# Final-norm preparation for the lower row tiles, rescheduled within the product loop of the FFN down projection

A Trainium2 kernel in Tile, reviewed for correctness before it was run.

## The reference

~~~python
import numpy as np
import jax
import jax.numpy as jnp
from jax import lax
D_MODEL = 1024
BATCH = 1
SEQ = 1024
DEPTH = 1
NSA_HEADS = 8
NSA_KV_GROUPS = 2
NSA_GROUP = NSA_HEADS // NSA_KV_GROUPS
NSA_HEAD_DIM = 64
ROPE_DIM = NSA_HEAD_DIM // 4
ROPE_THETA = 500000.0
CMP_BLOCK = 32
CMP_STRIDE = 16
CMP_HIDDEN = 256
SLC_BLOCK = 64
SLC_TOPK = 16
WINDOW = 512
Q_BLOCK = 128
RET_HEADS = 4
RET_QK_DIM = 128
RET_V_DIM = 256
RET_CHUNK = 128
RET_ROPE_THETA = 10000.0
D_FF = 2816
CONV_WIDTH = 3
EPS = 1e-6
NEG = -1e30
NSA_Q_W = NSA_HEADS * NSA_HEAD_DIM
NSA_KV_W = NSA_KV_GROUPS * NSA_HEAD_DIM
RET_QK_W = RET_HEADS * RET_QK_DIM
RET_V_W = RET_HEADS * RET_V_DIM
IN_SPLITS = (NSA_Q_W, 6 * NSA_KV_W, 3 * NSA_HEADS, RET_QK_W, RET_QK_W, RET_V_W, RET_V_W, 2 * D_MODEL)
IN_PROJ_W = sum(IN_SPLITS)
kernel_name = 'hybrid_nsa_retention_convffn'
def rms_norm(x, w):
    xf = x.astype(jnp.float32)
    y = xf * lax.rsqrt(jnp.mean(xf * xf, axis=-1, keepdims=True) + EPS)
    return (y * w.astype(jnp.float32)).astype(x.dtype)
def rope(x, rot_dim, theta):
    S = x.shape[1]
    half = rot_dim // 2
    inv = jnp.power(jnp.float32(theta), -jnp.arange(half, dtype=jnp.float32) / half)
    ang = jnp.arange(S, dtype=jnp.float32)[:, None] * inv[None, :]
    cos = jnp.cos(ang)[None, :, None, :]
    sin = jnp.sin(ang)[None, :, None, :]
    xr = x[..., :rot_dim].astype(jnp.float32)
    x1, x2 = xr[..., :half], xr[..., half:]
    rot = jnp.concatenate([x1 * cos - x2 * sin, x1 * sin + x2 * cos], axis=-1).astype(x.dtype)
    return jnp.concatenate([rot, x[..., rot_dim:]], axis=-1)
def masked_softmax(s, mask):
    p = jax.nn.softmax(jnp.where(mask, s, NEG), axis=-1)
    return jnp.where(mask, p, 0.0)
def nsa_attention(q, k_cmp, v_cmp, k_slc, v_slc, k_win, v_win, gates,
                  pe_k, w1_k, w2_k, pe_v, w1_v, w2_v):
    B, S = q.shape[0], q.shape[1]
    H, G, dh = NSA_KV_GROUPS, NSA_GROUP, NSA_HEAD_DIM
    scale = dh ** -0.5
    pos = jnp.arange(S)
    qg = q.reshape(B, S, H, G, dh)
    n_cmp = (S - CMP_BLOCK) // CMP_STRIDE + 1
    cmp_start = np.arange(n_cmp) * CMP_STRIDE
    cmp_idx = cmp_start[:, None] + np.arange(CMP_BLOCK)[None, :]
    def compress(t, pe, w1, w2):
        blk = t[:, cmp_idx] + pe[:, None, :]
        blk = jnp.swapaxes(blk, 2, 3).reshape(B, n_cmp, H, CMP_BLOCK * dh)
        return jax.nn.gelu(blk @ w1) @ w2
    kc = compress(k_cmp, pe_k, w1_k, w2_k)
    vc = compress(v_cmp, pe_v, w1_v, w2_v)
    s_cmp = jnp.einsum('bshgd,bchd->bhgsc', qg, kc).astype(jnp.float32) * scale
    mask_cmp = jnp.asarray(cmp_start + CMP_BLOCK - 1)[None, :] <= pos[:, None]
    p_cmp = masked_softmax(s_cmp, mask_cmp)
    o_cmp = jnp.einsum('bhgsc,bchd->bshgd', p_cmp.astype(vc.dtype), vc)
    n_slc = S // SLC_BLOCK
    slc_start = np.arange(n_slc) * SLC_BLOCK
    overlap = np.clip(np.minimum(cmp_start[:, None] + CMP_BLOCK, slc_start[None, :] + SLC_BLOCK)
                      - np.maximum(cmp_start[:, None], slc_start[None, :]), 0, None) / CMP_BLOCK
    imp = jnp.einsum('bhgsc,cj->bhsj', p_cmp, jnp.asarray(overlap, dtype=jnp.float32))
    cur = (pos // SLC_BLOCK)[:, None]
    jb = jnp.arange(n_slc)[None, :]
    forced = (jb == 0) | (jb == cur) | (jb == cur - 1)
    valid = jb <= cur
    imp = jnp.where(forced, jnp.inf, jnp.where(valid, imp, -jnp.inf))
    top_n = min(SLC_TOPK, n_slc)
    _, sel = lax.top_k(imp, top_n)
    k_blocks = jnp.swapaxes(k_slc.reshape(B, n_slc, SLC_BLOCK, H, dh), 1, 3)
    k_blocks = jnp.swapaxes(k_blocks, 2, 3)
    v_blocks = jnp.swapaxes(jnp.swapaxes(v_slc.reshape(B, n_slc, SLC_BLOCK, H, dh), 1, 3), 2, 3)
    n_q = S // Q_BLOCK
    q_chunks = jnp.moveaxis(qg.reshape(B, n_q, Q_BLOCK, H, G, dh), 1, 0)
    sel_chunks = jnp.moveaxis(sel.reshape(B, H, n_q, Q_BLOCK, top_n), 2, 0)
    pos_chunks = pos.reshape(n_q, Q_BLOCK)
    gather = jax.vmap(jax.vmap(lambda blocks, ix: blocks[ix]))
    def selected_block(args):
        qb, ib, tb = args
        kg = gather(k_blocks, ib)
        vg = gather(v_blocks, ib)
        s = jnp.einsum('bqhgd,bhqnkd->bhgqnk', qb, kg).astype(jnp.float32) * scale
        kpos = ib[..., None] * SLC_BLOCK + jnp.arange(SLC_BLOCK)
        mask = (kpos <= tb[None, None, :, None, None]).reshape(B, H, 1, Q_BLOCK, top_n * SLC_BLOCK)
        p = masked_softmax(s.reshape(B, H, G, Q_BLOCK, top_n * SLC_BLOCK), mask)
        return jnp.einsum('bhgqm,bhqmd->bqhgd', p.astype(vg.dtype),
                          vg.reshape(B, H, Q_BLOCK, top_n * SLC_BLOCK, dh))
    o_slc = lax.map(selected_block, (q_chunks, sel_chunks, pos_chunks))
    o_slc = jnp.moveaxis(o_slc, 0, 1).reshape(B, S, H, G, dh)
    kw = jnp.pad(k_win, ((0, 0), (WINDOW, 0), (0, 0), (0, 0)))
    vw = jnp.pad(v_win, ((0, 0), (WINDOW, 0), (0, 0), (0, 0)))
    band_len = Q_BLOCK + WINDOW
    band = np.arange(n_q)[:, None] * Q_BLOCK + np.arange(band_len)[None, :]
    kb = kw[:, band]
    vb = vw[:, band]
    qb = qg.reshape(B, n_q, Q_BLOCK, H, G, dh)
    s_win = jnp.einsum('bnqhgd,bnkhd->bnhgqk', qb, kb).astype(jnp.float32) * scale
    qi = np.arange(Q_BLOCK)[:, None]
    ki = np.arange(band_len)[None, :]
    k_abs = np.arange(n_q)[:, None, None] * Q_BLOCK + ki[None] - WINDOW
    win_mask = ((ki > qi) & (ki <= qi + WINDOW))[None] & (k_abs >= 0)
    p_win = masked_softmax(s_win, jnp.asarray(win_mask)[None, :, None, None])
    o_win = jnp.einsum('bnhgqk,bnkhd->bnqhgd', p_win.astype(vb.dtype), vb).reshape(B, S, H, G, dh)
    g = gates.reshape(B, S, H, G, 3)
    o = g[..., 0:1] * o_cmp + g[..., 1:2] * o_slc + g[..., 2:3] * o_win
    return o.reshape(B, S, NSA_HEADS * dh)
def retention(q, k, v):
    B, S, H, dk = q.shape
    dv = v.shape[-1]
    C = RET_CHUNK
    n = S // C
    f32 = jnp.float32
    q = rope(q, dk, RET_ROPE_THETA).astype(f32)
    k = rope(k, dk, RET_ROPE_THETA).astype(f32) * (dk ** -0.5)
    v = v.astype(f32)
    log_gamma = jnp.log1p(-jnp.exp2(-5.0 - jnp.arange(H, dtype=f32)))
    idx = jnp.arange(C, dtype=f32)
    diff = idx[:, None] - idx[None, :]
    decay_in = jnp.where(diff >= 0, jnp.exp(log_gamma[:, None, None] * jnp.maximum(diff, 0.0)), 0.0)
    q_decay = jnp.exp(log_gamma[None, :] * (idx[:, None] + 1.0))
    k_decay = jnp.exp(log_gamma[None, :] * (C - 1.0 - idx[:, None]))
    chunk_decay = jnp.exp(log_gamma * C)
    qc = q.reshape(B, n, C, H, dk)
    kc = k.reshape(B, n, C, H, dk)
    vc = v.reshape(B, n, C, H, dv)
    scores = jnp.einsum('bnihd,bnjhd->bnhij', qc, kc) * decay_in
    o_inner = jnp.einsum('bnhij,bnjhe->bnihe', scores, vc)
    def step(state, xs):
        qn, kn, vn = xs
        cross = jnp.einsum('bihd,bhde->bihe', qn, state) * q_decay[None, :, :, None]
        state = state * chunk_decay[None, :, None, None] + jnp.einsum(
            'bjhd,bjhe->bhde', kn * k_decay[None, :, :, None], vn)
        return state, cross
    state0 = jnp.zeros((B, H, dk, dv), f32)
    _, o_cross = lax.scan(step, state0, (jnp.moveaxis(qc, 1, 0), jnp.moveaxis(kc, 1, 0), jnp.moveaxis(vc, 1, 0)))
    o = o_inner + jnp.moveaxis(o_cross, 0, 1)
    return o.reshape(B, S, H, dv)
def head_group_norm(o, w):
    mean = jnp.mean(o, axis=-1, keepdims=True)
    var = jnp.mean(jnp.square(o - mean), axis=-1, keepdims=True)
    return (o - mean) * lax.rsqrt(var + EPS) * w.astype(jnp.float32)
def causal_dwconv(u, w, b):
    S = u.shape[1]
    up = jnp.pad(u, ((0, 0), (CONV_WIDTH - 1, 0), (0, 0)))
    y = b
    for j in range(CONV_WIDTH):
        y = y + w[j] * up[:, j:j + S]
    return y
def setup_inputs(seed: int = 0) -> dict:
    key = jax.random.key(seed)
    ks = jax.random.split(key, 20)
    f32 = jnp.float32
    L = DEPTH
    def nrm(k, shape, fan_in):
        return jax.random.normal(k, shape, f32) * (fan_in ** -0.5)
    def gain(k, shape):
        return 1.0 + 0.02 * jax.random.normal(k, shape, f32)
    return {
        'x': jax.random.normal(ks[0], (BATCH, SEQ, D_MODEL), f32),
        'norm_mix_w': gain(ks[1], (L, D_MODEL)),
        'w_in': nrm(ks[2], (L, D_MODEL, IN_PROJ_W), D_MODEL),
        'cmp_pe_k': 0.02 * jax.random.normal(ks[3], (L, CMP_BLOCK, NSA_HEAD_DIM), f32),
        'cmp_w1_k': nrm(ks[4], (L, CMP_BLOCK * NSA_HEAD_DIM, CMP_HIDDEN), CMP_BLOCK * NSA_HEAD_DIM),
        'cmp_w2_k': nrm(ks[5], (L, CMP_HIDDEN, NSA_HEAD_DIM), CMP_HIDDEN),
        'cmp_pe_v': 0.02 * jax.random.normal(ks[6], (L, CMP_BLOCK, NSA_HEAD_DIM), f32),
        'cmp_w1_v': nrm(ks[7], (L, CMP_BLOCK * NSA_HEAD_DIM, CMP_HIDDEN), CMP_BLOCK * NSA_HEAD_DIM),
        'cmp_w2_v': nrm(ks[8], (L, CMP_HIDDEN, NSA_HEAD_DIM), CMP_HIDDEN),
        'w_nsa_branch': nrm(ks[9], (L, NSA_Q_W, D_MODEL), NSA_Q_W),
        'ret_gn_w': gain(ks[10], (L, RET_HEADS, RET_V_DIM)),
        'w_ret_branch': nrm(ks[11], (L, RET_V_W, D_MODEL), RET_V_W),
        'w_mix_out': nrm(ks[12], (L, D_MODEL, D_MODEL), D_MODEL),
        'norm_ffn_w': gain(ks[13], (L, D_MODEL)),
        'w_ffn_up': nrm(ks[14], (L, D_MODEL, 2 * D_FF), D_MODEL),
        'ffn_conv_w': nrm(ks[15], (L, CONV_WIDTH, 2 * D_FF), CONV_WIDTH),
        'ffn_conv_b': 0.01 * jax.random.normal(ks[16], (L, 2 * D_FF), f32),
        'w_ffn_down': nrm(ks[17], (L, D_FF, D_MODEL), D_FF),
        'norm_final_w': gain(ks[18], (D_MODEL,)),
    }
def reference(x, norm_mix_w, w_in, cmp_pe_k, cmp_w1_k, cmp_w2_k, cmp_pe_v, cmp_w1_v, cmp_w2_v,
              w_nsa_branch, ret_gn_w, w_ret_branch, w_mix_out, norm_ffn_w, w_ffn_up, ffn_conv_w,
              ffn_conv_b, w_ffn_down, norm_final_w):
    B, S, _ = x.shape
    split_at = [int(v) for v in np.cumsum(IN_SPLITS)[:-1]]
    for layer in range(DEPTH):
        h = rms_norm(x, norm_mix_w[layer])
        proj = h @ w_in[layer]
        q_nsa, kv_nsa, g_nsa, q_ret, k_ret, v_ret, g_ret, g_merge = jnp.split(proj, split_at, axis=-1)
        q_nsa = rope(q_nsa.reshape(B, S, NSA_HEADS, NSA_HEAD_DIM), ROPE_DIM, ROPE_THETA)
        kv = kv_nsa.reshape(B, S, 6, NSA_KV_GROUPS, NSA_HEAD_DIM)
        k_cmp, v_cmp = kv[:, :, 0], kv[:, :, 1]
        k_slc = rope(kv[:, :, 2], ROPE_DIM, ROPE_THETA)
        v_slc = kv[:, :, 3]
        k_win = rope(kv[:, :, 4], ROPE_DIM, ROPE_THETA)
        v_win = kv[:, :, 5]
        nsa_gates = jax.nn.sigmoid(g_nsa.reshape(B, S, NSA_HEADS, 3))
        o_a = nsa_attention(q_nsa, k_cmp, v_cmp, k_slc, v_slc, k_win, v_win, nsa_gates,
                            cmp_pe_k[layer], cmp_w1_k[layer], cmp_w2_k[layer],
                            cmp_pe_v[layer], cmp_w1_v[layer], cmp_w2_v[layer])
        y_a = o_a @ w_nsa_branch[layer]
        o_r = retention(q_ret.reshape(B, S, RET_HEADS, RET_QK_DIM),
                        k_ret.reshape(B, S, RET_HEADS, RET_QK_DIM),
                        v_ret.reshape(B, S, RET_HEADS, RET_V_DIM))
        o_r = head_group_norm(o_r, ret_gn_w[layer]) * jax.nn.silu(
            g_ret.reshape(B, S, RET_HEADS, RET_V_DIM).astype(jnp.float32))
        y_b = o_r.astype(x.dtype).reshape(B, S, RET_V_W) @ w_ret_branch[layer]
        gate_a, gate_b = jnp.split(jax.nn.sigmoid(g_merge), 2, axis=-1)
        x = x + (gate_a * y_a + gate_b * y_b) @ w_mix_out[layer]
        h = rms_norm(x, norm_ffn_w[layer])
        u = causal_dwconv(h @ w_ffn_up[layer], ffn_conv_w[layer], ffn_conv_b[layer])
        u_gate, u_val = jnp.split(u, 2, axis=-1)
        x = x + (jax.nn.silu(u_gate) * u_val) @ w_ffn_down[layer]
    return rms_norm(x, norm_final_w)
_drawn_inputs = setup_inputs
def setup_inputs(seed=0):
    import zlib
    import numpy as np
    out = dict(_drawn_inputs(seed))
    spreads = {}
    factors = {'norm_mix_w': 3.577,
     'cmp_pe_k': 64.0,
     'cmp_pe_v': 64.0,
     'ret_gn_w': 8.0,
     'norm_ffn_w': 11.746,
     'ffn_conv_b': 24.031,
     'norm_final_w': 8.435}
    for name, (base, spread) in spreads.items():
        noise = np.random.default_rng([zlib.crc32(name.encode()), seed]).standard_normal(out[name].shape)
        drawn = base * np.exp(spread * noise) if base else spread * noise
        out[name] = jnp.asarray(drawn.astype(out[name].dtype))
    for name, factor in factors.items():
        out[name] = (out[name] * factor).astype(out[name].dtype)
    return out
~~~

## The kernel before

This version read memory that it had not written, or went out of bounds:

~~~text
RuntimeError: Attempt to read data for sbuf tensor ss7_13640 (id: 1863) accessed memory that's potentially conflicting with
  - bh11_9441 (line 883, id: 1258)
~~~

Parts that the change does not touch are left out, as marked.

~~~python
import heapq
from contextlib import ExitStack
import numpy as np
import concourse.bass as bass
import concourse.tile as tile
from concourse import mybir
from concourse._compat import with_exitstack
F32 = mybir.dt.float32
F32R = mybir.dt.float32r
BF = mybir.dt.bfloat16
AF = mybir.ActivationFunctionType
OP = mybir.AluOpType
AX = mybir.AxisListType
PSUM = bass.MemoryType.PSUM
P = 128
D = 1024
S = 1024
NT = S // P
KT = D // P
H = 8
G = 2
HG = H // G
DH = 64
ROT = 16
NCMP = 63
RH = 4
DK = 128
DV = 256
DFF = 2816
FT = DFF // P
EPS = 1e-6
C_Q, C_KV, C_GN, C_RQ, C_RK, C_RV, C_RG, C_MG = 0, 512, 1280, 1304, 1816, 2328, 3352, 4376
# ... lines 33 to 64 left out
CHUNK_DECAY = [float(np.exp(np.log1p(-np.exp2(np.float32(-5.0 - h))).astype(np.float32) * np.float32(P)))
               for h in range(RH)]
PE, ACT, DVE, POOL = (mybir.EngineType.PE, mybir.EngineType.Activation, mybir.EngineType.DVE, mybir.EngineType.Pool)
MARG = 0.5
DMA = "dma"
DELAY = {(DMA, ACT): 2.3, (PE, ACT): 0.27, (PE, DVE): 0.2, (ACT, DVE): 0.15, (DVE, ACT): 0.13,
         (ACT, PE): 0.1 + MARG, (DVE, PE): 0.13 + MARG, (POOL, PE): 0.15 + MARG,
         (PE, PE): 0.0, (ACT, ACT): 0.1, (DVE, DVE): 0.13}
class Plan:
# ... lines 74 to 84 left out
    def run(self):
# ... lines 86 to 100 left out
        while todo:
            moved = True
            while moved:
                moved = False
                for e, pool in pools.items():
# ... lines 106 to 108 left out
                    for n in pool:
                        if ready_at[n] <= now + 1e-9 and all(map(self.free, self.steps[n][5])):
                            key = (self.steps[n][2], n)
                            if best is None or key < best[0]:
# ... lines 113 to 138 left out
def hybrid_block(ctx: ExitStack, tc: tile.TileContext, a, c, out):
    nc = tc.nc
    const = ctx.enter_context(tc.tile_pool(name="const", bufs=1))
    wraw = ctx.enter_context(tc.tile_pool(name="wraw", bufs=2))
    wpool = ctx.enter_context(tc.tile_pool(name="wpool", bufs=5))
# ... lines 144 to 150 left out
    class Weights:
# ... lines 152 to 163 left out
        def fetch(self):
            raw = wraw.tile([P, 2, 512], F32, name="wr")
# ... lines 166 to 171 left out
        def high(self):
            hi = self.pools[0].tile([P, 2, 512], F32R, name="wh", tag=self.pools[2])
            nc.scalar.activation(hi[:, :, :self.n], self.raw[len(self.hi)], AF.Copy)
            self.hi.append(hi)
        def low(self):
            lo = self.pools[1].tile([P, 2, 512], F32R, name="wl", tag=self.pools[3])
# ... lines 178 to 183 left out
    ident = const.tile([P, P], F32, name="ident")
    cw = const.tile([P, 4, 2 * FT], F32, name="cw")
    warm = const.tile([P, 1], F32, name="warm")
    nc.vector.memset(warm, 1.0)
    nc.scalar.activation(warm, warm, AF.Sqrt)
    def rstd_steps(pool, v):
        n = v.shape[1]
        s = pool.tile([P, n], F32, name="rs_s", bufs=2)
        nc.scalar.activation(s, v, AF.Sqrt)
        yield
        y = pool.tile([P, n], F32, name="rs_y", bufs=2)
        nc.vector.reciprocal(y, s)
        t = pool.tile([P, n], F32, name="rs_t", bufs=2)
# ... lines 197 to 201 left out
        half = pool.tile([P, n], F32, name="rs_h", bufs=2)
        nc.vector.tensor_scalar(half, y, -0.5, None, op0=OP.mult)
        r = pool.tile([P, n], F32, name="rs_r", bufs=2)
# ... lines 205 to 208 left out
    def mean_square(pool, parts, junk):
        ss = pool.tile([P, len(parts)], F32, name="ss", bufs=2)
# ... lines 211 to 213 left out
        v = pool.tile([P, 1], F32, name="rs_v", bufs=2)
# ... lines 215 to 222 left out
    def transposed_split(psum, src, hi, lo, t, nk=KT, tag="tp"):
        for k in range(0, nk, 4):
            n = min(4, nk - k)
            ps = psum.tile([P, 4, P], F32, name=tag)
# ... lines 227 to 229 left out
    def mm3(ps, stat, mov, nk, first=True, last=True, more=False):
        n = 0
        for kt in range(nk):
            for sp, mp in ((0, 0), (0, 1), (1, 0)):
                nc.tensor.matmul(ps, stat(sp, kt), mov(mp, kt), start=(first and n == 0),
                                 stop=(last and n == 3 * nk - 1), skip_group_check=more)
                n += 1
    qo_stack = ctx.enter_context(ExitStack())
    qo_pool = qo_stack.enter_context(tc.tile_pool(name="qo", bufs=1))
    hpool = ctx.enter_context(ExitStack())
    hp = hpool.enter_context(tc.tile_pool(name="hT", bufs=1))
    hh = hp.tile([P, KT, S], F32R, name="hh")
    hl = hp.tile([P, KT, S], F32R, name="hl")
    hT = (hh, hl)
    dram = ctx.enter_context(tc.tile_pool(name="dram", bufs=1, space=bass.MemoryType.DRAM))
    bigs = ctx.enter_context(ExitStack())
    big = bigs.enter_context(tc.tile_pool(name="big", bufs=8, side="right"))
    qsb = qo_pool.tile([P, NT, H, DH], F32, name="qsb")
    oa = qsb.rearrange("p t h d -> p t (h d)").rearrange("p t (k q) -> p t k q", q=P)
    att = ExitStack()
    kvp = att.enter_context(tc.tile_pool(name="kvp", bufs=1, side="right"))
    kT = {"s": kvp.tile([P, G, 64 + S], F32R, name="kTs"), "w": kvp.tile([P, G, S], F32R, name="kTw")}
    vhl = {b: kvp.tile([P, NT, G, P], F32R, name=f"v{b}") for b in ("s", "w")}
    kcT = kT["s"][:, :, 0:64]
    nc.vector.memset(f32(kcT), 0.0)
    vc = kvp.tile([64, G, P], F32R, name="vc")
    nc.vector.memset(f32(vc), 0.0)
    gates = kvp.tile([P, NT, H, 3], F32, name="gates")
    nsa = ExitStack()
    np_ = nsa.enter_context(tc.tile_pool(name="nsap", bufs=1, side="right"))
    psA = nsa.enter_context(tc.tile_pool(name="psA", bufs=3, space=PSUM))
    kvw = Weights(w_in, 0, KT, [(C_KV, 512)], late=True)
    with tc.tile_pool(name="n1", bufs=2, side="right") as n1:
        gain = n1.tile([P, D], F32, name="gain1", bufs=1)
        for t in range(NT):
            xt = big.tile([P, D], F32, name="big")
# ... lines 266 to 271 left out
            h = big.tile([P, D], F32, name="big")
# ... lines 273 to 280 left out
    def proj(w, n, evac, tag="mm", pool=None, other=iter(()), cuts=(0, KT), keep=0, pairs=False):
        last = NT - 2 if pairs else NT
        for t in range(NT):
            if t <= last:
                ps = [(pool or psA).tile([P, 512], F32, name=tag) for _ in range(2 if t == last else 1)]
# ... lines 286 to 293 left out
    r16 = np_.tile([P, 2, NT, ROT], F32, name="r16")
# ... lines 295 to 297 left out
    def rope16(x, t, n, pool):
# ... lines 299 to 301 left out
        t1 = pool.tile([P, n, ROT], F32, name=f"rt1_{n}", bufs=2)
        t2 = pool.tile([P, n, ROT], F32, name=f"rt2_{n}", bufs=2)
# ... lines 304 to 308 left out
    def k_store(b, t, ps):
        ks = np_.tile([P, G, DH], F32, name="ks", bufs=2)
        nc.scalar.activation(ks, ps, AF.Copy)
        rope16(ks, t, G, np_)
        khl = np_.tile([P, G, 2, DH], F32R, name="khl", bufs=3)
        split(khl[:, :, 0, :], khl[:, :, 1, :], ks)
        def turn():
            pt = psA.tile([P, 4, P], F32, name="tp")
# ... lines 317 to 323 left out
    kvc = np_.tile([P, NT, 2, G, DH], F32, name="kvc")
# ... lines 325 to 336 left out
    stage = big.tile([P, D], F32, name="big")
    nc.sync.dma_start(stage[:, 0:c["masks"].shape[1]], c["masks"])
    masks = kvp.tile([P, 10, P], BF, name="masks")
# ... lines 340 to 342 left out
    mcmp = kvp.tile([P, 8 * NT + 56], BF, name="mcmp")
    nc.gpsimd.tensor_copy(mcmp, stage[:, 2 * P:2 * P + 8 * NT + 56])
    cp = nsa.enter_context(tc.tile_pool(name="cmp", bufs=1, side="right"))
    def compress():
        for i, x in enumerate("kv"):
            w1n, w2n, pen = f"cmp_w1_{x}", f"cmp_w2_{x}", f"cmp_pe_{x}"
            w1 = []
            for j in range(0, 16, 4):
                w1j = big.tile([P, 4, 256], F32, name="w1", tag="big")
                nc.sync.dma_start(w1j, a[w1n][0, j * P:(j + 4) * P].rearrange("(j p) n -> p j n", p=P))
                w1.append(w1j)
            w2 = cp.tile([P, 2, DH], F32, name="w2")
            nc.sync.dma_start(w2, a[w2n][0].rearrange("(j p) n -> p j n", p=P))
            pe = cp.tile([16, P], F32, name="pe")
            nc.sync.dma_start(pe, a[pen][0].rearrange("(j l) d -> j (l d)", l=2))
            pp = psA.tile([P, 4, P], F32, name="cm", bufs=2)
            nc.tensor.transpose(pp[:, 0, :16], pe, ident[:16, :16])
            yield
            peT = cp.tile([P, 16], F32, name="peT")
            nc.vector.tensor_copy(peT, pp[:, 0, :16])
            blk = [big.tile([P, 8, P], F32, name="blk", tag="big") for _ in range(2)]
            for g in range(G):
                k2 = big.tile([P, S], F32, name="k2", tag="big")
                for t0 in range(0, NT, 4):
                    pk = psA.tile([P, 4, P], F32, name="cm", bufs=2)
                    kd = cp.tile([P, 4, 2, DH], F32, name="kdup", bufs=2)
# ... lines 369 to 380 left out
            R = G * NCMP
            ph = psA.tile([P, 512], F32, name="cm", bufs=2)
# ... lines 383 to 387 left out
            xh = cp.tile([P, 256], F32, name="xh")
            nc.scalar.activation(xh[:R], ph[:R, :256], AF.Copy)
            u = cp.tile([P, 256], F32, name="u")
# ... lines 391 to 398 left out
            pt = psA.tile([P, 4, P], F32, name="cm", bufs=2)
            for j in range(2):
                nc.tensor.transpose(pt[:, j, :R], xh[:R, j * P:(j + 1) * P], ident[:R, :R])
            hid = cp.tile([P, 2, R], F32, name="hid")
            nc.vector.tensor_copy(hid, pt[:, :2, :R])
            yield
            if i == 0:
                pc = psA.tile([P, 512], F32, name="cm", bufs=2)
                for j in range(2):
                    nc.tensor.matmul(pc[:R, :DH], hid[:, j, :], w2[:, j, :], start=(j == 0), stop=(j == 1))
                khl = cp.tile([P, 2, DH], F32R, name="kchl")
                split(khl[:R, 0, :], khl[:R, 1, :], pc[:R, :DH])
                yield
                pt = psA.tile([P, 4, P], F32, name="cm", bufs=2)
                nc.tensor.transpose(pt[:, 0, :R], f32(khl[:R]).rearrange("p a d -> p (a d)"), ident[:R, :R])
                nc.scalar.activation(kcT[:, :, 0:NCMP], pt[:, 0, :R].rearrange("p (g c) -> p g c", g=G), AF.Copy)
            else:
                for g in range(G):
                    pc = psA.tile([P, 512], F32, name="cm", bufs=2)
# ... lines 418 to 425 left out
    cval = np_.tile([P, 1], F32, name="cval")
# ... lines 427 to 438 left out
    ap_ = att2.enter_context(tc.tile_pool(name="attn", bufs=2, side="right"))
    psS = att2.enter_context(tc.tile_pool(name="psS", bufs=2, space=PSUM))
    psF = att2.enter_context(tc.tile_pool(name="psF", bufs=1, space=PSUM))
    psB = att2.enter_context(tc.tile_pool(name="psB", bufs=1, space=PSUM))
# ... lines 443 to 447 left out
    gate_d = [dram.tile([P, S], F32, name=f"gate{j}") for j in range(2 * KT)]
# ... lines 449 to 451 left out
    LEAD = 4
    def queries(t, g, rank):
        box = {}
        def copy():
            box["qd"] = ap_.tile([P, HG, 2, DH], F32, name="qd", bufs=1)
            box["h"], box["l"] = (ap_.tile([P, HG, P], F32R, name=x) for x in ("qh", "ql"))
            nc.vector.tensor_copy(box["qd"], qsb[:, t, g * HG:(g + 1) * HG, None, :].to_broadcast([P, HG, 2, DH]))
        def turn():
            box["pq"] = psB.tile([P, HG, P], F32, name="pt", bufs=2)
# ... lines 461 to 471 left out
    def scores(box, wait, t, g, bs, rank, last_pe):
        lo_t = max(0, t - 4) if bs == (2,) else 0
        nk = t + 1 - lo_t if bs != (0,) else 0
        edge = bs == (2,) and t >= 4
        lead = 64 if 0 in bs else 0
        width = max(lead + nk * P, 256) if nk else 64
# ... lines 478 to 487 left out
        for h0 in range(0, HG, nh):
            tl = {}
            def score(h, tl=tl, h0=h0):
                if h == h0:
                    tl["sc"] = psS.tile([P, 1024], F32, name="sc")
                if h == 0:
                    x = ap_.tile([P, 2, 2, HG], F32, name="st", bufs=6)
                    for b in bs:
                        stat["nm", b], stat["w", b] = x[:, 0, min(b, 1)], x[:, 1, min(b, 1)]
                if 0 in bs and h == 0:
                    stat["pc"] = ap_.tile([P, HG * 64], F32, name="prc")
                if nk and h % per == 0:
                    stat["pr", h] = big.tile([P, D], F32, name="big")
# ... lines 501 to 537 left out
            for h in range(h0, h0 + nh):
                take = ["sc"] if h == h0 else []
                if h == 0:
                    take.append("st")
                if 0 in bs and h == 0:
                    take.append("prc")
                if nk and h % per == 0:
                    take.append("prob")
                st.append(plan.step(PE, max(2 * width / 2400, 0.22), rank, lambda h=h, f=score: f(h),
# ... lines 547 to 578 left out
    for t, g in pairs:
# ... lines 580 to 582 left out
        for b in range(3):
            if b not in done:
                both = b == 0 and 64 + (t + 1) * P <= 1024
                made, prev = scores(box, wait, t, g, (0, 1) if both else (b,), j - LEAD, prev)
                done.update(made)
# ... lines 588 to 590 left out
            for k in range(nk):
# ... lines 592 to 594 left out
                def turn(bx=bx, probs=probs, k=order[k], rows=rows):
                    bx["pt"] = psB.tile([P, HG, P], F32, name="pt", bufs=2)
                    for h in range(HG):
                        nc.tensor.transpose(bx["pt"][:rows, h, :], probs[h][:, k * P:k * P + rows], ident)
                def high(bx=bx, rows=rows):
                    bx["h"], bx["l"] = (ap_.tile([P, HG, P], F32R, name=x) for x in ("ph", "pl"))
# ... lines 601 to 603 left out
                def product(part, start, stop, bx=bx, rows=rows, v=v, acc=acc):
                    if start:
                        acc["pv"] = psB.tile([P, HG * P], F32, name="pv")
                    nc.tensor.matmul(acc["pv"], v, bx[part][:rows].rearrange("p h q -> p (h q)"), start=start,
                                     stop=stop)
                head = b == 0
                tail = b == 2 and k == nk - 1
                c0 = plan.step(PE, 0.44, j, turn, ends + [chain], take=["pt"],
                               drop=held if k == nk - 1 else [])
# ... lines 613 to 621 left out
        def shift(acc=acc):
            pvv = acc["pv"].rearrange("p (j two q) -> p j two q", two=2, q=P)
            acc["lo"] = ap_.tile([P, 2, P], F32, name="lo", bufs=1)
# ... lines 625 to 633 left out
    INF = 1e6
    last = None
    held = None
    for ch in range(4):
# ... lines 638 to 645 left out
        for i in range(4):
            for half in range(2):
                fx = {}
                n = 0
                for kt in range(KT):
                    for sp, mp in ((0, 0), (0, 1), (1, 0)):
                        def mul(fx=fx, n=n, kt=kt, sp=sp, mp=mp, i=i, half=half, w=w):
                            if n == 0:
                                fx["ps"] = psF.tile([P, 512], F32, name="fill")
                            nc.tensor.matmul(fx["ps"], w.at(sp, kt, i * P, P),
                                             hT[mp][:, kt, half * 512:half * 512 + 512],
                                             start=(n == 0), stop=(n == 3 * KT - 1))
                        done = i == 3 and half == 1 and n % 6 == 5
                        last = plan.step(PE, 0.216, j * (ch * 8 + i * 2 + half + n / 24) / 32, mul,
                                         [last] + ([conv[kt // 2]] if conv else []),
# ... lines 661 to 663 left out
                def evac(fx=fx, ch=ch, i=i, half=half):
                    sg = ap_.tile([P, 512], F32, name="sg", bufs=1)
# ... lines 666 to 673 left out
    big2 = bigs.enter_context(tc.tile_pool(name="big2", bufs=8, side="right"))
    ret = ExitStack()
    rp = ret.enter_context(tc.tile_pool(name="ret", bufs=1, side="right"))
    psM = ret.enter_context(tc.tile_pool(name="psM", bufs=3, space=PSUM))
    psR = ret.enter_context(tc.tile_pool(name="psR", bufs=2, space=PSUM))
    o_r = [big2.tile([P, D], F32, name="big2") for _ in range(NT)]
    rope = rp.tile([P, 2, NT, DK // 2], F32, name="rope128")
    nc.sync.dma_start(rope, c["rope128"])
    dmask = rp.tile([P, RH, P], F32, name="dmask")
    nc.sync.dma_start(dmask, c["dmask"])
    qdec = rp.tile([P, RH, P], F32, name="qdec")
    nc.sync.dma_start(qdec, c["qdec"])
    kdec = rp.tile([P, RH], F32, name="kdec")
    nc.sync.dma_start(kdec, c["kdec"])
    gnw = big.tile([P, RH * DV], F32, name="big")
# ... lines 689 to 693 left out
    def parts(src, name):
        out = [rp.tile(list(src.shape), F32R, name=f"{name}{i}", bufs=2) for i in range(2)]
        split(*out, src)
        return out
    def mm3h(ps, stat, mov, h, first, last):
        for n, (sp, mp) in enumerate(((0, 0), (0, 1), (1, 0))):
            nc.tensor.matmul(ps[:, h, :], stat[sp][:, h, :], mov[mp][:, h, :], start=(first and n == 0),
                             stop=(last and n == 2))
    ws = [pair_weights(0), pair_weights(1)]
    nxt = next(ws[0])
    for p in range(2):
        heads = range(2 * p, 2 * p + 2)
        qkb = [big.tile([P, 2, 4, DK], F32, name="qk", tag="big") for _ in range(NT // 2)]
        qk = [qkb[t // 2][:, t % 2] for t in range(NT)]
        def evac_qk(t, ps):
# ... lines 709 to 711 left out
            t1 = rp.tile([P, 4, 2, DK // 2], F32, name="t1")
            t2 = rp.tile([P, 4, 2, DK // 2], F32, name="t2")
# ... lines 714 to 722 left out
        stats = rp.tile([P, NT, 2, 6], F32, name="stats")
        mv = rp.tile([P, NT, 2, 2], F32, name="mv")
        state = rp.tile([P, 2, DV], F32, name="state")
        states = []
        ch = [{} for _ in range(NT)]
        def turn(t):
            pt = psR.tile([P, 4, P], F32, name="rt")
            for i in range(4):
                nc.tensor.transpose(pt[:, i, :], qk[t][:, i, :], ident)
            ch[t]["qkT"] = rp.tile([P, 4, P], F32, name="qkT")
            nc.scalar.activation(ch[t]["qkT"], pt, AF.Copy)
        def inner(t):
            qkT = ch[t].pop("qkT")
            pss = psR.tile([P, 2, P], F32, name="pss", bufs=1)
            for h in range(2):
                nc.tensor.matmul(pss[:, h, :], qkT[:, 2 + h, :], qkT[:, h, :], start=True, stop=True)
            f = rp.tile([P, 2, P], F32, name="f", bufs=2)
            nc.vector.tensor_mul(f, pss, dmask[:, 2 * p:2 * p + 2, :])
            ch[t]["sT"] = parts(f, "sT")
            if t:
                f = rp.tile([P, 2, P], F32, name="f", bufs=2)
                nc.vector.tensor_mul(f, qkT[:, 0:2, :], qdec[:, 2 * p:2 * p + 2, :])
                ch[t]["qd"] = parts(f, "qd")
        def values(t, ps):
            v = big.tile([P, 2, 2, DV], F32R, name="v", tag="big")
            split(v[:, 0], v[:, 1], ps.rearrange("p (h e) -> p h e", h=2))
            ch[t]["v"] = (v[:, 0], v[:, 1])
            if t < NT - 1:
                kd = [rp.tile([P, 2, DK], F32R, name=f"kd{i}") for i in range(2)]
# ... lines 752 to 757 left out
        def outer(t):
            po = psR.tile([P, 2, DV], F32, name="po", bufs=1)
# ... lines 760 to 767 left out
            if t < NT - 1:
                pst = psR.tile([P, 2, DV], F32, name="pst", bufs=1)
# ... lines 770 to 777 left out
                both = [rp.tile([P, 2, DV], F32R, name=f"s{i}", tag=f"t{i + 1}") for i in range(2)]
# ... lines 779 to 790 left out
        def finish():
            outer(NT - 1)
            var = rp.tile([P, NT * 2], F32, name="var")
            nc.vector.tensor_scalar(var, mv[:, :, :, 1].rearrange("p t h -> p (t h)"), EPS, None, op0=OP.add)
            norm["rs"] = rstd_of(rp, var)
            norm["nb"] = rp.tile([P, NT * 2], F32, name="nb")
# ... lines 797 to 802 left out
        if p == 1:
            oaT = [[], []]
            for k in range(4):
                for part in range(2):
                    oaT[part].append(big.tile([P, NT, P], F32R, name="oaT", tag="big"))
                split(oaT[0][k], oaT[1][k], oa[:, :, k, :])
        def evac_g(t, ps):
            sg = rp.tile([P, 512], F32, name="t1")
# ... lines 811 to 826 left out
    mp = ms.enter_context(tc.tile_pool(name="map", bufs=1, side="right"))
    pss_ = ExitStack()
    ps2 = pss_.enter_context(tc.tile_pool(name="ps2", bufs=2, space=PSUM))
    ps1 = pss_.enter_context(tc.tile_pool(name="ps1", bufs=4, space=PSUM))
    def gated(j):
        m = mp.tile([P, S], F32, name=f"ma{j % KT}" if j < KT else "gb", bufs=1 if j < KT else 3)
# ... lines 833 to 837 left out
    op_ = ort.enter_context(tc.tile_pool(name="ort", bufs=1))
    orT = tuple(op_.tile([P, KT, S], F32R, name=f"orT{i}") for i in range(2))
    for ch in range(2):
        nx = Weights(w_a, 0, 4, [(512, 512)]) if ch == 0 else Weights(w_b, 0, KT, [(0, 512)])
        for i in range(4):
            m = gated(ch * 4 + i)
            ps = ps2.tile([P, S], F32, name="mm2")
# ... lines 845 to 851 left out
    with ort:
        craw = wraw.tile([P, 2, 512], F32, name="wr").rearrange("p a b -> p (a b)")
# ... lines 854 to 856 left out
        pc = ps1.tile([P, 4, P], F32, name="tp")
# ... lines 858 to 860 left out
        for ch in range(2):
            nx = Weights(w_b, 0, KT, [(512, 512)]) if ch == 0 else Weights(w_mix, 0, KT, [(0, 512)])
            for i in range(4):
                j = ch * 4 + i
                m = gated(KT + j)
                ps = ps2.tile([P, S], F32, name="mm2")
# ... lines 867 to 869 left out
                mhj = big2.tile([P, S], F32R, name="mh", tag="big2")
                mlj = big.tile([P, S], F32R, name="ml", tag="big")
# ... lines 872 to 877 left out
    psX = ctx.enter_context(tc.tile_pool(name="psX", bufs=8, space=PSUM, reuse_waits="tile"))
    def bank():
        return psX.tile([P, 512], F32, name="f")
    ups = ExitStack()
    cbp = ups.enter_context(tc.tile_pool(name="cb", bufs=1))
    bh, bl = ({k: cbp.tile([P, 4, 512], F32R, name=f"{part}{k}") for k in ("11", "21", "22")} for part in ("bh", "bl"))
    x1_d = [[dram.tile([P, 512], F32, name=f"x1_{t}_{n}") for n in range(2)] for t in range(NT)]
    w_dn = a["w_ffn_down"][0]
    mix = ExitStack()
    mx = mix.enter_context(tc.tile_pool(name="mix", bufs=1))
    gain2 = mx.tile([P, D], F32, name="gain2")
# ... lines 889 to 895 left out
    def piece(t, h):
        at = slice((t % 4) * P, (t % 4) * P + P)
        got = []
        for kh in range(2):
            pt = psX.tile([P, 4, P], F32, name="f")
            for i in range(4):
                nc.tensor.transpose(pt[:, i, :], h[kh][:, i * P:(i + 1) * P], ident)
            full = mx.tile([P, 4, P], F32, name="pc", bufs=16)
# ... lines 904 to 919 left out
    for ch in range(2):
        nx = Weights(w_mix, 0, KT, [(512, 512)]) if ch == 0 else None
        pair = []
        for t in range(NT):
            x1[t][ch] = mx.tile([P, 512], F32, name="x1", bufs=9)
# ... lines 925 to 932 left out
            if ch == 1:
                h = [mx.tile([P, 512], F32, name="h", bufs=3) for _ in range(2)]
# ... lines 935 to 946 left out
    tpp = tp.enter_context(tc.tile_pool(name="tp", bufs=1, side="right", reuse_waits="tile"))
    for k in ("t2", "t3", "t1", "t4"):
        bh[k], bl[k] = (tpp.tile([P, 4, 512], F32R, name=f"{part}{k}") for part in ("bh", "bl"))
# ... lines 950 to 958 left out
    cpool = ups.enter_context(tc.tile_pool(name="cp", bufs=9, reuse_waits="tile"))
    c2p = ups.enter_context(tc.tile_pool(name="c2", bufs=12, reuse_waits="tile"))
    def c4():
        return cpool.tile([P, 2, 512], F32, name="c4")
    def c2(dtype=F32):
        return c2p.tile([P, 512], dtype, name="c2")
    act_d = [dram.tile([P, 2, 512], F32, name=f"act{f}") for f in range(FT)]
    HT = FT // 2
    s_d, t_d = ([dram.tile([HT, P, 512], F32, name=f"{x}{i}") for i in range(4)] for x in "st")
    def parts2(src, engine):
        hi = wpool.tile([P, 2, 512], F32R, name="wh")
        lo = wpool.tile([P, 2, 512], F32R, name="wl")
        split(hi, lo, src, engine)
        return hi, lo
    def raw_up(f, i):
        r = wraw.tile([P, 2, 512], F32, name="wr")
# ... lines 975 to 989 left out
        nc.vector.tensor_sub(s2[:, 0], g[:, 0], v[:, 0])
        nc.vector.tensor_sub(s2[:, 1], g[:, 1], s[:, 1])
        p = parts2(s2, nc.vector)
        w["s3"], w["s4"] = ([x[:, i] for x in p] for i in range(2))
        hi, lo = c2(F32R), c2(F32R)
        split(hi, lo, v[:, 1], nc.gpsimd)
        w["a22"] = [hi, lo]
        return w
    def prod(ps, w, k, first=True, last=True):
        mm3(ps, lambda part, kt: w[part][:, kt * P:(kt + 1) * P], lambda part, kt: (bh, bl)[part][k][:, kt, :], 4,
            first, last, not first)
    def conv(src, f):
        y = c4().rearrange("p a b -> p (a b)")
        nc.scalar.activation(y, src, AF.Identity, scale=cw[:, 2, f:f + 1], bias=cw[:, 3, f:f + 1])
        nc.vector.scalar_tensor_tensor(y[:, 1:], src[:, :S - 1], cw[:, 1, f:f + 1], y[:, 1:], op0=OP.mult, op1=OP.add)
        nc.vector.scalar_tensor_tensor(y[:, 2:], src[:, :S - 2], cw[:, 0, f:f + 1], y[:, 2:], op0=OP.mult, op1=OP.add)
        return y
    def start_up(w):
        x = bank()
        prod(x, w["a11"], "11")
        p1 = c2()
        nc.scalar.activation(p1, x, AF.Copy)
        return x, p1
    def up(f, w, begun=None):
        x, p1 = begun or start_up(w)
        y = bank()
        prod(y, w["s2"], "t2")
        u2 = c2()
        nc.vector.tensor_add(u2, y, p1)
        q = bank()
        prod(q, w["s3"], "t3")
        u3 = c2()
        nc.vector.tensor_add(u3, q, u2)
        z = bank()
        prod(z, w["s1"], "t1")
        cg, cv = c4(), c4()
        nc.vector.tensor_add(cv[:, 1], z, u3)
        if not begun:
            prod(x, w["a12"], "21", False, True)
        nc.scalar.activation(cg[:, 0], x, AF.Copy)
        prod(q, w["a22"], "t4", False, True)
        nc.vector.tensor_add(cv[:, 0], q, u2)
        prod(z, w["s4"], "22", False, True)
        nc.vector.tensor_add(cg[:, 1], z, u2)
        yg = conv(cg.rearrange("p a b -> p (a b)"), f)
        nc.scalar.activation(yg, yg, AF.Silu)
        yv = conv(cv.rearrange("p a b -> p (a b)"), FT + f)
        nc.vector.tensor_mul(yg, yg, yv)
        yg = yg.rearrange("p (a b) -> p a b", b=512)
        nc.sync.dma_start(act_d[f], yg)
        return yg
    def t_sums(j):
        x, y = c4(), c4()
        for r, k in ((x, j), (y, HT + j)):
            nc.sync.dma_start(r.rearrange("p a b -> p (a b)"), w_dn[k * P:(k + 1) * P, :])
        nc.vector.tensor_sub(x[:, 0], x[:, 1], x[:, 0])
        nc.vector.tensor_sub(x[:, 1], y[:, 1], x[:, 1])
        nc.vector.tensor_sub(y[:, 1], y[:, 1], x[:, 0])
        nc.vector.tensor_sub(y[:, 0], y[:, 0], y[:, 1])
        for i, r in ((0, x[:, 0]), (2, x[:, 1]), (1, y[:, 1]), (3, y[:, 0])):
            nc.sync.dma_start(t_d[i][j], r)
    def s_sums(j, z):
        x, y = c4(), c4()
        nc.sync.dma_start(x, act_d[j])
        nc.vector.tensor_add(y[:, 0], x[:, 1], z[:, 1])
        nc.vector.tensor_sub(y[:, 1], y[:, 0], x[:, 0])
        nc.vector.tensor_sub(x[:, 0], x[:, 0], x[:, 1])
        nc.vector.tensor_sub(x[:, 1], z[:, 0], y[:, 1])
        for i, r in ((0, y[:, 0]), (1, y[:, 1]), (2, x[:, 0]), (3, x[:, 1])):
            nc.sync.dma_start(s_d[i][j], r)
    uw = {}
    begun = {}
    LEAD = 5
    for f in range(LEAD):
        uw[f], _ = first_weights(f)
        begun[f] = start_up(uw[f])
        prod(begun[f][0], uw[f]["a12"], "21", False, True)
    def weights(f):
        if f in uw:
            return other_weights(f, uw.pop(f))
        return other_weights(f, *first_weights(f))
    nx = weights(0)
    for f in range(FT):
        w, nx = nx, weights(f + 1) if f + 1 < FT else None
        z = up(f, w, begun.pop(f, None))
        if 1 <= f <= HT:
            t_sums(f - 1)
        if f >= HT:
            s_sums(f - HT, z)
    tp.close()
    ups.close()
    STEPS = [(j, min(2, HT - j)) for j in range(0, HT, 2)]
    NS = len(STEPS)
    raws = ctx.enter_context(tc.tile_pool(name="raws", bufs=3, side="right", reuse_waits="tile"))
    sparts = ctx.enter_context(tc.tile_pool(name="sparts", bufs=3, side="right", reuse_waits="tile"))
    xp = ctx.enter_context(tc.tile_pool(name="xp", bufs=1, reuse_waits="tile"))
    W = {"b11": (0, 0), "b21": (1, 0), "b22": (1, 1)}
    A = {"a11": (0, 0), "a12": (1, 0), "a22": (1, 1)}
    def prepared(sk, tk, j, n):
        s, t = raws.tile([P, 2, 512], F32, name="rs"), raws.tile([P, 2, 512], F32, name="rt")
        if sk in A:
            kh, sh = A[sk]
            for i in range(n):
                nc.sync.dma_start(s[:, i], act_d[kh * HT + j + i][:, sh])
        else:
            nc.sync.dma_start(s[:, :n], s_d[int(sk[1]) - 1][j:j + n].rearrange("k p n -> p k n"))
        if tk in W:
            kh, nh = W[tk]
            r0 = (kh * HT + j) * P
            src = w_dn[r0:r0 + n * P, nh * 512:nh * 512 + 512].rearrange("(k p) n -> p k n", p=P)
        else:
            src = t_d[int(tk[1]) - 1][j:j + n].rearrange("k p n -> p k n")
        nc.sync.dma_start(t[:, :n], src)
        got = []
        for x, pool, names in ((s, sparts, ("sh", "sl")), (t, wpool, ("wh", "wl"))):
            p = [pool.tile([P, 2, 512], F32R, name=k) for k in names]
            split(p[0][:, :n], p[1][:, :n], x[:, :n])
            got.append(p)
        return got
    x1 = {}
    def fetch_x(t, n):
        x1[t, n] = xp.tile([P, 512], F32, name=f"x{t}{n}")
        nc.sync.dma_start(x1[t, n], x1_d[t][n])
    def add_to(t, n, src):
        nc.vector.tensor_tensor(x1[t, n], src, x1[t, n], OP.add)
    gain3 = xp.tile([P, D], F32, name="gain3")
    def scaled(t, n, r, engine):
        x, c = x1[t, n], slice(n * 512, n * 512 + 512)
        if engine is nc.scalar:
            nc.scalar.activation(x, x, AF.Copy, scale=r)
        else:
            nc.vector.scalar_tensor_tensor(x, x, r, gain3[:, c], op0=OP.mult, op1=OP.mult)
        nc.sync.dma_start(out[0, t * P:(t + 1) * P, c], x)
    def squares(t, n, ss):
        junk = xp.tile([P, 512], F32, name="junk", bufs=2)
        nc.scalar.activation(junk, x1[t, n], AF.Square, scale=D ** -0.5, accum_out=ss[:, n:n + 1])
    def rstd(ss):
        v = xp.tile([P, 1], F32, name="rs_v", bufs=2)
        nc.vector.tensor_scalar(v, ss[:, 0:1], EPS, ss[:, 1:2], op0=OP.add, op1=OP.add)
        return rstd_of(xp, v)
    ss = {t: xp.tile([P, 2], F32, name=f"ss{t}") for t in range(NT)}
    p1 = []
    def gained(t):
        squares(t, 1, ss[t])
        nc.vector.tensor_mul(x1[t, 1], x1[t, 1], gain3[:, 512:])
    def done_1(q, b):
        p1.append(xp.tile([P, 512], F32, name=f"p1{q}"))
        nc.scalar.activation(p1[q], b, AF.Copy)
    def done_2(q, b):
        add_to(q, 0, b)
        for t, n in ((q, 1), (4 + q, 0), (4 + q, 1)):
            add_to(t, n, p1[q])
    def done_3(q, b):
        add_to(q, 1, b)
        squares(q, 0, ss[q])
        squares(q, 1, ss[q])
        r = rstd(ss[q])
        for n in range(2):
            scaled(q, n, r, nc.vector)
    def done_7(q, b):
        add_to(4 + q, 1, b)
    def done_4(q, b):
        add_to(4 + q, 0, b)
        squares(4 + q, 0, ss[4 + q])
        r = rstd(ss[4 + q])
        scaled(4 + q, 1, r, nc.scalar)
        scaled(4 + q, 0, r, nc.vector)
    PRODUCTS = [("a11", "b11", "x", False, done_1, False), ("a12", "b21", "x", True, done_2, True),
                ("s2", "t2", "y", False, lambda q, b: add_to(q, 1, b), True),
                ("s1", "t1", "z", False, lambda q, b: add_to(4 + q, 1, b), True),
                ("s3", "t3", "y", True, done_7, True), ("s4", "b22", "z", True, done_3, True),
                ("a22", "t4", "y", True, done_4, False)]
    units = [(i, j) for i in range(7) for j in range(NS)]
    ready = {}
    banks = {}
    later = []
    AHEAD = 2
    TAIL = 3
    for at, (i, j) in enumerate(units):
        for x in units[at:at + AHEAD + 1]:
            if x not in ready:
                ready[x] = prepared(*PRODUCTS[x[0]][:2], *STEPS[x[1]])
        if i == 0 and j == 2:
            nc.sync.dma_start(gain3, bcast_rows(a["norm_final_w"], D))
        if i < 2 and at >= 3 and len(x1) < 2 * NT:
            for _ in range(2):
                fetch_x(len(x1) // 2, len(x1) % 2)
        _, _, name, onto, done, wait = PRODUCTS[i]
        if j == 0 and not onto:
            banks[name] = [bank() for _ in range(4)]
        if i == 6 and j >= NS - TAIL:
            if j < NS - 1:
                continue
            group = [(6, k) for k in range(NS - TAIL, NS)]
        else:
            group = [(i, j)]
        for q in range(4):
            b = banks[name][q]
            for x in group:
                (sh, tt) = ready[x]
                mm3(b, lambda part, k: sh[part][:, k, q * P:(q + 1) * P], lambda part, k: tt[part][:, k, :],
                    STEPS[x[1]][1], not onto and x[1] == 0, x[1] == NS - 1, onto)
            if j == NS - 1 and not wait:
                done(q, b)
        if i == 6 and j < 4:
            gained(4 + j)
        if j < NS - 1 and later:
            later.pop(0)()
        if j == NS - 1 and wait:
            later = [lambda q=q, d=done, b=banks[name][q]: d(q, b) for q in range(4)]
def _up_layout(w):
    w = w[0].reshape(2, KT // 2, P, 2, FT, P)
    return np.ascontiguousarray(w.transpose(4, 2, 3, 0, 1, 5)).reshape(FT, P, 4 * 512)
_LAYOUT = {"w_ffn_up": _up_layout}
_OUT = ((1, S, D), "float32")
def kernel(**inputs):
    import concourse.bacc as _bacc
    from concourse.bass_utils import run_bass_kernel_spmd as _run
    nc = _bacc.Bacc("TRN2", target_bir_lowering=False, num_devices=1, dynamic_dma_scratch_size=1024)
    arrays = {}
    def given(name, v):
        v = np.ascontiguousarray(v)
        arrays[f"in_{name}"] = v
        return nc.dram_tensor(f"in_{name}", v.shape, mybir.dt.from_np(v.dtype), kind="ExternalInput").ap()
    a = {k: given(k, _LAYOUT.get(k, lambda v: v)(v)) for k, v in inputs.items()}
    c = {k: given("c_" + k, v) for k, v in _constants().items()}
    out = nc.dram_tensor("out", _OUT[0], F32, kind="ExternalOutput").ap()
    with tile.TileContext(nc) as tc:
        hybrid_block(tc, a, c, out)
    r = _run(nc, [arrays], core_ids=[0])
    return r.results[0]["out"]
~~~

## The change

The down projection runs seven Strassen-Winograd products over six k-steps each, and does much of the row tiles' residual, RMS statistics and gain work while later products keep the tensor engine busy. The change moves `gained`, which squares the right half of row tiles 4 to 7 and applies the final gain to it, from the last product to the one before. There the four tiles are taken in steps 2 to 5, each two steps after `done_7` has completed its right half. The last product can then run its final three steps as one group per bank, and `ss[4]` to `ss[7]` are complete before `done_4` reads them.

~~~diff
--- before.py
+++ after.py
@@ -1190,10 +1190,10 @@
                 mm3(b, lambda part, k: sh[part][:, k, q * P:(q + 1) * P], lambda part, k: tt[part][:, k, :],
                     STEPS[x[1]][1], not onto and x[1] == 0, x[1] == NS - 1, onto)
             if j == NS - 1 and not wait:
                 done(q, b)
-        if i == 6 and j < 4:
-            gained(4 + j)
+        if i == 5 and j > 1:
+            gained(2 + j)
         if j < NS - 1 and later:
             later.pop(0)()
         if j == NS - 1 and wait:
             later = [lambda q=q, d=done, b=banks[name][q]: d(q, b) for q in range(4)]
~~~

## The check

The check is the build for the chip, then a run in the instruction-level simulator with its race detector on. The run must end, and the outputs must be finite and agree with the reference within bounds. The ways it can end:

A. it passes
B. a data race: two accesses to the same memory (SBUF, PSUM or DRAM) that nothing orders, a PSUM bank conflict among them
C. a semaphore race: a wait that different increments can meet, or an increment or clear that is not ordered with a wait and can change what the wait sees
D. deadlock or hang: instructions wait on each other for ever, whether the build finds the cycle, the simulator stops, or the run times out
E. NaN or inf turns up in an output or on the way
F. wrong values: finite, but they differ from the reference by more than the check allows
G. a read of memory that was never written or still holds another tile's data, or an access out of bounds
H. the build refuses the kernel: no space, an operand or instruction that the hardware rules do not allow, or a check of the builder such as low-precision accumulation
I. the chip stops the program with an error

## The review, before the run

**Trip counts.** `FT` is 22 and `HT` is 11, so `STEPS` starts at 0, 2, 4, 6, 8 and 10, and `NS` is 6. `TAIL` is 3. In product 6, steps 3 and 4 hit `if j < NS - 1: continue`, and step 5 runs the group (6,3), (6,4), (6,5).

**The old fault.** `gained(4 + j)` stood below that `continue`, so only tiles 4, 5 and 6 were handled. `ss[7][:, 1:2]` was never written, and `rstd(ss[7])` read it. That matches the reported message.

**`gained` in its new place.** Product 5 has no `continue`, so steps 2 to 5 give tiles 4, 5, 6 and 7. `x1[4+q, 1]` receives p1 in `done_2`, s1·t1 after product 3, and s2·t2 + s3·t3 in `done_7`.
- `done_7(0..3)` pops at (5,0), (5,1), (5,2) and (5,3).
- `gained(4..7)` runs at (5,2), (5,3), (5,4) and (5,5), two steps after its input is final.
- Nothing adds to these halves afterwards, so squaring and then scaling in place is sound.

**`ss` columns.** For tiles 4 to 7, column 1 comes from `gained` and column 0 from `squares(4 + q, 0, ss[4 + q])` inside `done_4`, before `rstd`. The earlier read error is closed.

**`gain3`.** It is loaded at (0,2) and first read at (5,2). The right half gets its gain in `gained` and only the factor `r` in `scaled(4 + q, 1, r, nc.scalar)`. The left half gets both at once. No gain is applied twice.

**PSUM.** `x`, `y` and `z` use four banks each out of eight, and `x` is finished before `z` is allocated. `done_7` reads `y` during product 5, and product 6 writes `y` again only afterwards. Tile orders accesses to the same tile. `start` is false for the accumulating products, and `stop` falls on step 5. The change touches none of this.

**Slots.** The tail needs three `sh`/`sl` pairs, and `sparts` has `bufs=3`. `wpool` has five. `junk` has two buffers, and Tile serialises their reuse. The old version built with the same pools.

**Deferred evacuations: the least trusted place.** `later.pop(0)()` is also below the `continue`, and it runs only when `j < NS - 1`. At (5,5), `later` becomes `done_3(0)` to `done_3(3)`. The pops in product 6 are as follows.
- (6,0) runs `done_3(0)`, (6,1) runs `done_3(1)`, and (6,2) runs `done_3(2)`.
- (6,3) and (6,4) leave by `continue`.
- (6,5) fails `j < NS - 1`.

One entry remains in the list, and nothing drains it after the loop. Products 1 to 4 are safe because the product after each of them has five popping steps. Only product 6 has three.

`done_3(3)` is the only caller of `scaled(3, 0, ...)` and `scaled(3, 1, ...)`, whose `nc.sync.dma_start(out[0, t * P:(t + 1) * P, c], x)` writes row tile 3. Rows 384 to 511 of `out` are therefore never written, which is 131072 of 1048576 elements. The s1·t1 + s4·b22 bank for q = 3 is also never added to `x1[3, 1]`.

**How it would show.** No instruction reads the missing data. `ss[3]` is neither written nor read, so the read checker has nothing to object to. The same unused tile built and simulated before. Memory that was never written holds NaN in the simulator, so the finiteness check on `out` should fail. If the output buffer were zeroed beforehand, the same hole would appear as wrong values.

**Numerics elsewhere.** The Winograd combinations for the four quadrants are right as written. Earlier phases are unchanged, and the old run reached the end of the kernel.

Chances: A 4%, B 1%, C 1%, D 2%, E 69%, F 16%, G 5%, H 1%, I 1%.

Forecast: E

## The result

The version produced NaN or inf.

~~~text
output 0 (1, 1024, 1024): relative error nan (under 2e-2 is asked for); farthest at (0, 384, 0): nan for 0.9666962623596191; 131072 of 1048576 elements are not finite
~~~

## The repair

A later version passed the same check. Against the failing version:

~~~diff
--- before.py
+++ after.py
@@ -1187,20 +1187,21 @@
             b = banks[name][q]
             for x in group:
                 (sh, tt) = ready[x]
                 mm3(b, lambda part, k: sh[part][:, k, q * P:(q + 1) * P], lambda part, k: tt[part][:, k, :],
                     STEPS[x[1]][1], not onto and x[1] == 0, x[1] == NS - 1, onto)
             if j == NS - 1 and not wait:
                 done(q, b)
         if i == 5 and j > 1:
             gained(2 + j)
-        if j < NS - 1 and later:
-            later.pop(0)()
+        for _ in range(0 if j == NS - 1 else 2 if i == 6 and j else 1):
+            if later:
+                later.pop(0)()
         if j == NS - 1 and wait:
             later = [lambda q=q, d=done, b=banks[name][q]: d(q, b) for q in range(4)]
 def _up_layout(w):
     w = w[0].reshape(2, KT // 2, P, 2, FT, P)
     return np.ascontiguousarray(w.transpose(4, 2, 3, 0, 1, 5)).reshape(FT, P, 4 * 512)
 _LAYOUT = {"w_ffn_up": _up_layout}
 _OUT = ((1, S, D), "float32")
 def kernel(**inputs):
     import concourse.bacc as _bacc
~~~

## Why

**The fault.** Each waiting product leaves four deferred evacuations in a list: `later = [lambda q=q, d=done, b=banks[name][q]: d(q, b) for q in range(4)]`. They are taken out one at a time by `if j < NS - 1 and later:` and `later.pop(0)()`. That pop stands below an early exit: `if i == 6 and j >= NS - TAIL:` followed by `if j < NS - 1:` and `continue`.

`HT` is 11, so `STEPS` has six entries and `NS` is 6. `TAIL` is 3, so in product 6 the steps 3 and 4 leave by `continue`. Step 5 gets past it, but fails `j < NS - 1`.

**Order of events.** At (5,5) the list is filled with `done_3` for q = 0, 1, 2 and 3. The steps (6,0), (6,1) and (6,2) run the first three. No later step pops, and no code after the loop drains the list, so `done_3` for q = 3 is never called.

`done_3` holds the only calls of `scaled` for row tiles 0 to 3. For tile 3 the DMA `nc.sync.dma_start(out[0, t * P:(t + 1) * P, c], x)` is therefore never issued for either half. Rows 384 to 511 of `out` stay unwritten, and the simulator fills such memory with NaN.

The size is 128 rows by 1024 columns, or 131072 elements. The message counts 131072 elements that are not finite and names (0, 384, 0), the first element of that tile.

**Relation to the change.** The diff does not touch the pop. The version before had the same three pops, but it stopped first at the read of `ss7`, because `gained(4 + j)` for j = 3 also stood below the `continue`. Moving `gained` to product 5, which has no early exit, cured that read and let the run reach the output comparison. Both failures come from the same `continue`; the change moved only one of the two statements whose skipping did harm.

**The repair.** `for _ in range(0 if j == NS - 1 else 2 if i == 6 and j else 1):` sets how many entries a step may take. In product 6 it gives one at step 0, two at step 1 and two at step 2. So q = 0 runs at (6,0), q = 1 and 2 at (6,1), and q = 3 at (6,2), all before the steps that leave early. The inner `if later:` protects the fifth attempt, which finds the list empty. In products 0 to 5 the loop still allows one pop, if the list holds an entry, at each of steps 0 to 4 and none at step 5, as before.

This is a cure: the missing addition, statistics, scaling and store of row tile 3 are now issued. It does not merely fill the output. The repair diff shows nothing else changed, and `if i == 5 and j > 1:` with `gained(2 + j)` is unchanged context.

**What is not settled.** The message gives a count and one position, not every position. That the 131072 elements are exactly rows 384 to 511 is inferred from the code, from that match, and from a repair that changes only the pops.

## On a chip

The fault would do harm on a chip too: no store to rows 384 to 511 of `out` is ever issued, so the caller would get whatever the buffer held before. This rests on the code; nothing shown says what an unwritten output holds on hardware, so NaN is not assured there.

## The review in hindsight

The forecast E was right, and for a cause that the message and the repair support. The deciding step was to see that `later.pop(0)()` also stands below the `continue`, and not only the statement that the change had moved. Counting "(6,0) runs `done_3(0)`, (6,1) runs `done_3(1)`, and (6,2) runs `done_3(2)`" against four entries left one over. The review then followed that entry to the store it owned and reached rows 384 to 511 and 131072 elements. The message gives that count and a position in the first of those rows.

It also separated E from G correctly: no instruction reads the missing data, so the read checker had nothing to refuse.

One supporting line was too strong. "The old run reached the end of the kernel" goes beyond the earlier message, which shows only that the run got as far as a read of `ss7`. The forecast did not depend on it.

## What to carry to other kernels

When a loop body has a `continue`, list every statement below it and count, per trip, what each skipped statement still owed. For a list of deferred work, count entries put in against pops that can really execute, and look for a drain after the loop. When a repair moves one statement out from under an early exit, check the other statements there, because the first failure can hide the second. When a store to an output that the kernel does not read back is never issued, a read checker has nothing to object to, so match the set of output tiles against the calls that write them.
